# A change to a kernel

A Trainium2 kernel in raw Bass. Each change is traced through the code before it is run; then its result is given, and at the end why.

## The inputs

From the reference program:

~~~python
D_MODEL = 1024
BATCH = 1
SEQ = 512
DEPTH = 2
N_A_LAYERS = DEPTH // 2
N_B_LAYERS = DEPTH - N_A_LAYERS
SSM_GROUP = 16
SSM_GROUPS = D_MODEL // SSM_GROUP
SSM_STATE = 64
SSM_CHUNK = 128
DT_MIN = 1e-3
DT_MAX = 1e-1
HEAD_DIM = 64
N_HEADS = D_MODEL // HEAD_DIM
N_KV_HEADS = N_HEADS // 4
GQA_GROUP = N_HEADS // N_KV_HEADS
WINDOW = 128
ATTN_BLOCK = 128
ROPE_THETA = 500000.0
ROT_DIM = HEAD_DIM // 4
D_FF = 4 * D_MODEL
PLE_DIM = 256
RMS_EPS = 1e-6
NEG_INF = -1e30
RET_HEADS = 8
RET_DK = 64
RET_DV = 128
RET_CHUNK = 128
CONV_W = 1024
CONV_K = 3
MLA_HEADS = 8
MLA_NOPE = 128
MLA_ROPE = 64
MLA_DV = 128
Q_LORA = 384
KV_LORA = 256
ROPE_BASE = 10000.0
EPS = 1e-6
N_EVEN = (DEPTH + 1) // 2
N_ODD = DEPTH // 2
RET_QK = RET_HEADS * RET_DK
RET_V = RET_HEADS * RET_DV
EVEN_SPLITS = (RET_QK, RET_QK, RET_V, RET_V, CONV_W, CONV_W, CONV_W, CONV_W)
EVEN_IN = sum(EVEN_SPLITS)
EVEN_MIX = RET_V + CONV_W
MLA_QK = MLA_NOPE + MLA_ROPE
MLA_V = MLA_HEADS * MLA_DV
def setup_inputs(seed=0):
    out = dict(first_inputs(seed))
    for name, value in second_inputs(seed + 1).items():
        if name != "x":
            out[name + "_2"] = value
    return out
def setup_inputs(seed=0):
    import zlib
    import numpy as np
    out = dict(_drawn_inputs(seed))
    spreads = {}
    factors = {'norm_mix': 3.442,
     'ssm_lambda_re': 8.0,
     'kv_norm': 5.161,
     'attn_sinks': 3.323,
     'norm_ple': 8.0,
     'post_norm_2': 2.852,
     'even_conv_b_2': 8.0,
     'ret_gn_2': 5.016,
     'q_a_norm_2': 8.0,
     'kv_a_norm_2': 4.708}
    for name, (base, spread) in spreads.items():
        noise = np.random.default_rng([zlib.crc32(name.encode()), seed]).standard_normal(out[name].shape)
        drawn = base * np.exp(spread * noise) if base else spread * noise
        out[name] = __import__('jax').numpy.asarray(drawn.astype(out[name].dtype))
    for name, factor in factors.items():
        out[name] = (out[name] * factor).astype(out[name].dtype)
    return out
~~~

## The kernel

This version passes the check below. Parts that the changes do not touch are left out, as marked.

~~~python
from contextlib import ExitStack
import numpy as np
import concourse.bass as bass
from concourse import mybir
F32 = mybir.dt.float32
FR = mybir.dt.float32r
I32 = mybir.dt.int32
ALU = mybir.AluOpType
ACT = mybir.ActivationFunctionType
AX_X = mybir.AxisListType.X
P = 128
TOK = 512
D = 1024
KT = D // P
# ... lines 15 to 19 left out
GR, GH, NST = 64, 16, 64
ST = P // GH
NC = TOK // ST
LEVELS = 6
assert 2 ** LEVELS == NC
SG = 8
NSL = GR // SG
QUARTERS = 4
GQ = GR // QUARTERS
W8 = SG * P
HD, NKV, GQA, WIN = 64, 4, 4, 128
NB = TOK // P
RH, RDK = 8, 64
MH, MN, MR = 8, 128, 64
QL, KL = 384, 256
RING = 4
SLOTS = 4
# ... lines 37 to 45 left out
S0, SEG0, OUT0, NSTR, SEGS = {}, {}, {}, {}, {}
# ... lines 47 to 93 left out
def program(nc, a):
    with ExitStack() as top:
# ... lines 96 to 99 left out
        ps = top.enter_context(nc.psum_tensor("ps", [P, 8, 512], F32))
        NRM, SX, SY, SZ = 4, 5, 6, 7
# ... lines 102 to 104 left out
        with ExitStack() as s5:
# ... lines 106 to 114 left out
            dec = area(s5, "dec", [P, SG, NC])
# ... lines 116 to 122 left out
            tab = area(s5, "tab", [P, 26, GR])
# ... lines 124 to 139 left out
        rcos = area(main, "rcos", [P, TOK])
        rsin = area(main, "rsin", [P, TOK])
        ev = area(main, "ev", [P, 2, TOK])
        sg = area(main, "sg", [P, TOK])
        sq = area(main, "sq", [P, TOK])
# ... lines 145 to 148 left out
        X = {}
# ... lines 150 to 183 left out
        with ExitStack() as st:
            qn = area(st, "qn", [P, MH, TOK])
            kn = area(st, "kn", [P, MH, TOK])
            qr = area(st, "qr", [P, 4, TOK])
            kr = area(st, "kr", [P, TOK])
            v3 = area(st, "v3", [P, NB, D])
            cm = area(st, "cm", [P, TOK])
            sm3 = area(st, "sm3", [P, SLOTS, TOK])
# ... lines 192 to 201 left out
        evac = sem("evac")
# ... lines 203 to 212 left out
        rope_done = sem("rope_done")
        vt_ps = sem("vt_ps")
        vt_done = sem("vt_done")
# ... lines 216 to 223 left out
        c_ready = sem("c_ready")
# ... lines 225 to 236 left out
        def gain(name, m):
            return gp[:, GC[name].start + m:GC[name].start + m + 1]
# ... lines 239 to 244 left out
        def over(x, axis, n):
            x = x.unsqueeze(axis)
            shape = list(x.shape)
            shape[axis] = n
            return x.to_broadcast(shape)
# ... lines 250 to 261 left out
        def output_matrices(eng, ch, sl, scratch):
            gs = slice(sl * SG, (sl + 1) * SG)
# ... lines 264 to 268 left out
        def _(sp):
# ... lines 270 to 285 left out
            def change_over(dst, src, done):
                for b in range(2):
                    sp.dma_start(dst[64 * b:64 * b + 64, :], src[64 - 64 * b:128 - 64 * b, :]).then_inc(done, 16)
# ... lines 289 to 302 left out
            sp.dma_start(ev[:, :, :], a["p"][0, :, :, :]).then_inc(in_p, 16)
            sp.dma_start(h[:, :, :], a["xfm"]).then_inc(in_h, 16)
            sp.dma_start(rcos[:, :].bitcast(I32), a["pos"].partition_broadcast(P)).then_inc(in_pos, 16)
            def back(sl):
                sp.wait_ge(y_out[sl % 2], 16 * (sl // 2 + 1))
                for g in range(SG):
                    sp.dma_start(yfm[GH * g:GH * (g + 1), sl, :, :],
                                 ysc[sl, :, g * NC:(g + 1) * NC].rearrange("(t h) c -> h t c", h=GH)).then_inc(in_y[sl], 16)
# ... lines 311 to 327 left out
        def _(pool):
# ... lines 329 to 346 left out
            nc.gpsimd.tensor_tensor(u[:, :, :], u[:, :, :], gch[:, :].unsqueeze(2).to_broadcast([P, GR, NC]), ALU.mult).then_inc(u_gain, 1)
            scratch = G[:, :, :].rearrange("p b m -> p (b m)")
            for q in range(QUARTERS):
                gs = slice(q * GQ, (q + 1) * GQ)
                nc.gpsimd.memset(Wc[:, gs, 0:1], 1.0)
                ch.link(nc.gpsimd.memset(Wsn[:, gs, 0:1], 0.0))
                for k in range(LEVELS):
                    m = 2 ** k
                    w_r, w_i = (over(wt[:, k, b, gs], 2, m) for b in range(2))
                    s1, s2, s3, s4 = (scratch[:, b * 512:b * 512 + GQ * m].rearrange("p (g c) -> p g c", c=m) for b in range(4))
                    nc.gpsimd.tensor_tensor(s1, Wc[:, gs, 0:m], w_r, ALU.mult)
                    nc.gpsimd.tensor_tensor(s2, Wsn[:, gs, 0:m], w_i, ALU.mult)
                    nc.gpsimd.tensor_tensor(s3, Wc[:, gs, 0:m], w_i, ALU.mult)
                    ch.link(nc.gpsimd.tensor_tensor(s4, Wsn[:, gs, 0:m], w_r, ALU.mult))
                    nc.gpsimd.tensor_tensor(Wc[:, gs, m:2 * m], s1, s2, ALU.subtract)
                    last = nc.gpsimd.tensor_tensor(Wsn[:, gs, m:2 * m], s3, s4, ALU.add)
# ... lines 363 to 366 left out
            pool.wait_ge(c_ready, 1)
# ... lines 368 to 374 left out
        def _(act):
# ... lines 376 to 380 left out
            nc.scalar.activation(tab[:, 0, :], lam[:, 2, :], ACT.Exp).then_inc(tabs, 1)
            act.wait_ge(ang, 1)
            act.wait_ge(in_cst, 32)
            nc.scalar.activation(tab[:, 5, :], tab[:, 1, :], ACT.Exp)
            nc.scalar.activation(tab[:, 6, :], tab[:, 4, :], ACT.Sin)
            ch.link(nc.scalar.activation(tab[:, 7, :], tab[:, 4, :], ACT.Abs))
            nc.scalar.activation(tab[:, 8, :], tab[:, 7, :], ACT.Sin, bias=C("halfpi"), scale=-1.0).then_inc(tabs, 1)
            act.wait_ge(in_x, 16)
            nc.scalar.activation(S[:, :, :], u[:, :, :], ACT.Square).then_inc(sq_x, 1)
            act.wait_ge(ss_ps, 1)
            nc.scalar.activation(ssum[:, 1, :], ps[:, NRM, 0:NC], ACT.Sqrt, bias=eps, scale=1.0 / D).then_inc(std_x, 1)
            for sl in range(NSL):
                if sl:
                    act.wait_ge(v_ps, sl)
                for half in range(2):
                    act.wait_ge(et_ps, 2 * sl + half + 1)
                    nc.scalar.copy(ET[:, 4 * half:4 * half + 4, :], ps[:, 2 + half, :].rearrange("p (g n) -> p g n", g=4)).then_inc(et_sb, 1)
# ... lines 398 to 403 stand in the diff
                    slot, turn = t % RING, t // RING + 1
                act.wait_ge(raw_in[slot], 16 * turn)
                if not isinstance(seg, int) or seg > 0:
                    act.wait_ge(seg_done, seg)
                nc.scalar.activation(whi[:, slot, :], raw[:, slot, :], ACT.Copy).then_inc(hi_ready, 1)
            def ahead(name, l):
# ... lines 410 to 415 left out
            def answer(ins):
                ins.then_inc(to_dve, 1)
# ... lines 418 to 420 left out
            def high(dst, m, src, scale=None):
                if scale is None:
                    nc.scalar.activation(X[dst][0][:, m, :], src, ACT.Copy).then_inc(x_hi, 1)
                else:
                    nc.scalar.activation(X[dst][0][:, m, :], src, ACT.Copy, scale=scale).then_inc(x_hi, 1)
                xs[0] += 1
            def root(n):
                nrm[0] += 1
                act.wait_ge(nrm_ps, nrm[0])
                nc.scalar.activation(std[:, :], ps[:, NRM, :], ACT.Sqrt, bias=eps, scale=1.0 / n).then_inc(nrm_std, 1)
# ... lines 431 to 442 left out
            for k in range(2):
                high("C", k, ev[:, k, :])
            for m in range(KT):
                act.wait_ge(in_y[m], 16 * SG)
# ... lines 447 to 452 left out
            ch.link(nc.scalar.activation(rcos[:, :], rsin[:, :], ACT.Abs))
            nc.scalar.activation(rsin[:, :], rsin[:, :], ACT.Sin)
            answer(nc.scalar.activation(rcos[:, :], rcos[:, :], ACT.Sin, bias=C("halfpi"), scale=-1.0))
            for m in range(KT):
                ahead("glu", 2 * m)
                ahead("glu", 2 * m + 1)
                o = OUT0["glu"] + 2 * m
# ... lines 460 to 467 stand in the diff
                    name = f"{kind}{layer}_{c}"
                    if kind == "up":
                        dst = X["AC"[c % 2]][0]
                        with act.Fori(0, 8 // RING) as i:
                            for j in range(RING):
                                ahead_loop(name, i, j)
                                act.wait_ge(evac, OUT0[name] + RING * i + j + 1)
                                nc.scalar.activation(sg[:, :], ev[:, 0, :], ACT.Square)
                                nc.scalar.activation(dst[:, RING * i + j, :], ev[:, 0, :], ACT.Square).then_inc(x_hi, 1)
                        xs[0] += 8
                    elif c < CHUNKS - 1:
                        with act.Fori(0, 8 // RING) as i:
                            for j in range(RING):
                                ahead_loop(name, i, j)
                    else:
# ... lines 483 to 490 stand in the diff
                    ahead(f"gate{layer}", m)
                    act.wait_ge(evac, OUT0[f"gate{layer}"] + m + 1)
                    answer(nc.scalar.activation(sg[:, :], ev[:, 0, :], ACT.Sigmoid))
                    asked()
                    if layer == 0:
                        high("A", m, h[:, m, :], gain("kvn", m))
                        high("C", m, h[:, m, :], gain("mix1", m))
                    else:
                        high("C", m, h[:, m, :], finpre[:, m:m + 1])
                        nc.scalar.activation(cy[:, :], h[:, m, :], ACT.Square, scale=gain("fin", m))
                    answer(nc.scalar.activation(sq[:, :], h[:, m, :], ACT.Square))
# ... lines 502 to 508 left out
            for l in range(NSTR["kv"]):
# ... lines 510 to 512 left out
            for j in range(2):
                act.wait_ge(vt_ps, j + 1)
                nc.scalar.copy(v1[:, :, j * P:(j + 1) * P], ps[:, NRM, :].rearrange("p (n d) -> p n d", n=NB)).then_inc(vt_done, 1)
            act.dma_start(sq[:, :], a["p"][1, :, 0, :]).then_inc(in_p, 16)
            act.dma_start(acc[:, :], a["p"][1, :, 1, :]).then_inc(in_p, 16)
            def exp1(un):
                b, q0 = un // 2 % 2, 16 * (un % SLOTS)
                sink = gain("sink", un // 4 * 2 + b)
                asked()
                for n in range(2):
                    nc.scalar.activation(sm1[:, un % SLOTS, n, :], sm1[:, un % SLOTS, n, :], ACT.Exp, bias=cols[:, q0 + 4 + n:q0 + 5 + n],
                                         scale=float(HD) ** -0.5, accum_out=cols[:, q0 + 6 + n:q0 + 7 + n])
                answer(nc.scalar.activation(cols[:, q0 + 8:q0 + 10], cols[:, q0 + 4:q0 + 6], ACT.Exp, bias=sink))
            exp1(0)
            exp1(1)
            for un in range(U1):
# ... lines 529 to 531 left out
                nc.scalar.copy(pt1[:, un % 2, :], ps[:, 2 + un % 2, :]).then_inc(pt_ready, 1)
                if un % 4 == 1 and un > 4:
                    m = un // 4 - 1
                    act.wait_ge(o_ps, m + 1)
                    high("A", m, ps[:, SX + m % 2, :])
                if un % 4 == 2 and un // 4 + 2 < NSTR["q"]:
                    ahead("q", un // 4 + 2)
            act.wait_ge(o_ps, KT)
            high("A", KT - 1, ps[:, SX + (KT - 1) % 2, :])
            act.wait_ge(in_p, 48)
            for k in range(2):
                high("C", k, (sq, acc)[k][:, :])
# ... lines 544 to 551 stand in the diff
            gate(1)
            E0 = OUT0["even"]
            for l in range(2):
                ahead("even", l)
            root(D)
            nrm[0] += 1
            asked()
# ... lines 559 to 567 stand in the diff
                    value(2 + m - 1, v2, m - 1)
            value(2 + 7, v2, 7)
            for m in range(8):
                ahead("even", 16 + m)
                act.wait_ge(evac, E0 + 16 + m + 1)
                nc.scalar.activation(sgr[:, m, :], ev[:, m % 2, :], ACT.Silu).then_inc(silu_done, 1)
            def head_squares(hh):
                act.wait_ge(r_ps, hh + 1)
                nc.scalar.activation(sq[:, :], ps[:, (SZ, SY)[hh % 2], :], ACT.Square).then_inc(ssq_ready, 1)
            for t in range(8):
# ... lines 578 to 587 left out
                answer(nc.scalar.activation(cy[:, :], cu[:, 0:TOK], ACT.Identity, bias=gain("cb", t), scale=gain("cw", t)))
# ... lines 589 to 592 left out
                act.wait_ge(evac, E0 + 24 + 4 * t + 4)
                answer(nc.scalar.activation(sg[:, :], ev[:, 0, :], ACT.Silu))
# ... lines 595 to 600 left out
            def post(name):
                for m in range(KT):
                    for l in ((2 * m, 2 * m + 1) if name == "eout" else (m,)):
                        ahead(name, l)
                    act.wait_ge(evac, OUT0[name] + m + 1)
                    answer(nc.scalar.activation(sq[:, :], (ybuf if name == "eout" else ybuf3)[:, m, :], ACT.Square))
# ... lines 607 to 609 left out
            for m in range(KT):
# ... lines 611 to 613 left out
                nc.scalar.activation(squares[m % 2][:, :], h[:, m, :], ACT.Square)
                high("A", m, h[:, m, :], gain("pre1", m))
            root(D)
            O0 = OUT0["odd"]
            ahead("odd", 0)
            for m in range(5):
                ahead("odd", 1 + m)
                act.wait_ge(evac, O0 + 1 + m + 1)
                high("L", m, kn[:, m, :], gain("qa", m) if m < 3 else gain("kva", m - 3))
                answer(nc.scalar.activation(sq[:, :], kn[:, m, :], ACT.Square))
                if m == 2:
                    root(QL)
            for l in range(NSTR["qb"]):
                ahead("qb", l)
# ... lines 628 to 636 stand in the diff
                answer(nc.scalar.activation(sm3[:, un % SLOTS, 0:n], sm3[:, un % SLOTS, 0:n], ACT.Exp, bias=cols[:, q0 + 1:q0 + 2],
                                            scale=MSCALE, accum_out=cols[:, q0 + 2:q0 + 3]))
            def gates(m):
                act.wait_ge(evac, OUT0["mgate"] + m + 1)
                nc.scalar.activation(sg3[:, m, :], sg3[:, m, :], ACT.Silu).then_inc(silu_done, 1)
            exp3(0)
            exp3(1)
            for un in range(U3):
                n = (un % NB + 1) * P
# ... lines 646 to 648 left out
                nc.scalar.copy(ev[:, un % 2, 0:n], ps[:, 2 + un % 2, 0:n]).then_inc(pt_ready, 1)
                if un % NB == 0 and un:
                    gates(un // NB - 1)
                if un % NB == 1 and un > NB:
                    act.wait_ge(o_out, un // NB)
                    high("C", un // NB - 1, sg[:, :])
                if un % NB == 2:
                    ahead("mgate", un // NB)
            gates(MH - 1)
            act.wait_ge(o_out, MH)
            high("C", MH - 1, sg[:, :])
# ... lines 660 to 662 left out
        def _(pe):
# ... lines 664 to 675 left out
            nc.tensor.matmul(ps[:, NRM, 0:NC], blk[:, :], ssum[:, 0, :], start=True, stop=True).then_inc(ss_ps, 1)
            transpose_inputs(0)
            for sl in range(NSL):
                pe.wait_ge(c_ready, 1)
                for g in range(SG):
                    gg = sl * SG + g
# ... lines 682 to 717 left out
            def strip(name, l, j, x, xt, step=1, each=None):
                slot, bank = (S0[name] + j) % RING, (OUT0[name] + j) % RING
                pe.wait_ge(lo_ready, S0[name] + l + 1)
                pe.wait_ge(evac, OUT0[name] + l - RING + 1)
# ... lines 722 to 728 left out
            def strip_part(name, l, part, x):
                slot = (S0[name] + l) % RING
                if part == 0:
                    pe.wait_ge(lo_ready, S0[name] + l + 1)
                    pe.wait_ge(evac, OUT0[name] + l)
# ... lines 734 to 750 left out
            def short_strip(name, l, per, k_tiles, x, xt, x0=0):
                slot = (S0[name] + l) % RING
                pe.wait_ge(lo_ready, S0[name] + l + 1)
                for q in range(per):
                    o = OUT0[name] + per * l + q
                    if o >= RING:
                        pe.wait_ge(evac, o - RING + 1)
# ... lines 758 to 761 left out
            def norm(src=None, bank=NRM):
                nrm[0] += 1
                pe.wait_ge(ssq_ready, nrm[0])
                nc.tensor.matmul(ps[:, bank, :], C("ones"), acc[:, :] if src is None else src, start=True, stop=True).then_inc(nrm_ps, 1)
# ... lines 766 to 768 left out
                        strips(f"up{layer}_{c}", "B", XT[f"mlp{layer}"], between=None if c else norm)
                    else:
                        strips(f"down{layer}_{c}", "AC"[c % 2], XT[f"hid{layer}_{c}"])
                strips(f"gate{layer}", "B", XT[f"gate{layer}"], between=norm)
            def partners(n, perm, src, bank):
                nc.tensor.matmul(ps[:, bank, :], C(perm), src, start=True, stop=True).then_inc(rope_ps, 1)
            def transposes(src, bank, n=NB):
                for k in range(n):
                    last = nc.tensor.transpose(ps[:, bank, k * P:(k + 1) * P], src[:, k * P:(k + 1) * P], C("ident"))
                return last
# ... lines 779 to 784 left out
            pe.wait_ge(evac, OUT0["q"] + 1)
            partners(0, "perm1", kv1[:, 0, :], SX)
            partners(1, "perm1", kv1[:, 1, :], SY)
            for j in range(2):
                if j:
                    pe.wait_ge(vt_done, j)
                transposes(kv1[:, 2 + j, :], NRM).then_inc(vt_ps, 1)
            partners(2, "perm1", q1[:, 0, :], SZ)
            pe.wait_ge(vt_done, 2)
            for part in range(4):
                strip_part("q", 1, part, "C")
            def scores1(un):
                m, b, r = un // 4, un // 2 % 2, slice(64 * (un // 2 % 2), 64 * (un // 2 % 2) + 64)
                pe.wait_ge(rope_done, 3 + m)
# ... lines 799 to 805 left out
            def values1(un):
# ... lines 807 to 809 left out
                if un == 0:
                    pe.wait_ge(vt_done, 2)
# ... lines 812 to 825 left out
            for un in range(U1):
# ... lines 827 to 829 left out
                if un % 4 == 0 and m + 1 < KT:
                    pe.wait_ge(rope_done, 3 + m)
                    pe.wait_ge(evac, OUT0["q"] + m + 2)
# ... lines 833 to 855 left out
            for m in range(8):
                even(8 + m)
                if m >= 2:
                    pe.wait_ge(rope_done, 10 + m - 1)
                partners(10 + m, "perm2", (q2 if m < 4 else k2)[:, m % 4, :], SX + m % 2)
                if m:
                    pe.wait_ge(evac, OUT0["even"] + 8 + m)
                    if m > 1:
                        pe.wait_ge(vt_done, 2 + m - 1)
                    transposes(ev[:, (m - 1) % 2, :], SZ).then_inc(vt_ps, 1)
            pe.wait_ge(evac, OUT0["even"] + 16)
            pe.wait_ge(vt_done, 2 + 7)
            transposes(ev[:, 1, :], SZ).then_inc(vt_ps, 1)
# ... lines 869 to 871 left out
            pe.wait_ge(rope_done, 18)
            pe.wait_ge(vt_done, 10)
            def ret_scores(jp):
# ... lines 875 to 877 left out
                transposes(k2[:, jp, :], SX).then_inc(rk_ps, 1)
# ... lines 879 to 884 left out
            def ret_keys_values(jp):
                pe.wait_ge(rk_sb, jp + 1)
                for n in range(NB - 1):
                    for b in range(2):
                        hh = 2 * jp + b
                        last = nc.tensor.matmul(ps[64 * b:64 * b + 64, SX, n * P:(n + 1) * P], k2[:, jp, n * P + 64 * b:n * P + 64 * b + 64],
                                                v2[:, n, hh * P:(hh + 1) * P], start=True, stop=True)
                last.then_inc(rkv_ps, 1)
            def ret_out(jp, b):
# ... lines 894 to 896 left out
                for n in range(NB):
                    cc = slice(n * P, (n + 1) * P)
                    last = nc.tensor.matmul(ps[:, (SZ, SY)[b], cc], v2[:, n, hh * P:(hh + 1) * P], ev[:, 1, cc], start=True, stop=(n == 0))
                    if n:
                        last = nc.tensor.matmul(ps[:, (SZ, SY)[b], cc], acc[r, cc], q2[r, jp, cc], start=False, stop=True)
                last.then_inc(r_ps, 1)
            for l in range(32):
# ... lines 904 to 911 left out
                elif l % 8 == 4:
                    norm(sq[:, :])
                    ret_out(jp, 1)
                elif l % 8 == 5:
                    norm(sq[:, :])
            with pe.Fori(0, 2) as i:
                for j in range(8):
                    slot, bank = (S0["eout"] + j) % RING, (OUT0["eout"] + j // 2) % RING
                    pe.wait_ge(lo_ready, S0["eout"] + j + 1 + 8 * i)
                    if j % 2 == 0:
                        pe.wait_ge(evac, OUT0["eout"] + j // 2 - RING + 1 + 4 * i)
                    x, xt = ("A", XT["conv"]) if j % 2 == 0 else ("C", XT["ret"])
                    for k in range(KT):
                        if j < 2:
                            pe.wait_ge(x_lo, xt + k + 1)
                        last = product(slot, k, bank, X[x][0][:, k, :], X[x][1][:, k, :], j % 2 == 0 and k == 0, j % 2 == 1 and k == KT - 1)
                    last.then_inc(seg_done, 1)
            norm()
            for l in range(NSTR["odd"]):
                strip("odd", l, l, "A", XT["odd"], each=None if l else add_squares)
                if l == 1:
                    pe.wait_ge(evac, OUT0["odd"] + 1)
                    partners(18, "perm2", kr[:, :], SX)
                if l == 4:
                    norm()
            for l in range(NSTR["qb"]):
                short_strip("qb", l, 2, 3, "L", XT["lat"])
# ... lines 939 to 953 stand in the diff
                r = slice(64 * (hh % 2), 64 * (hh % 2) + 64)
                pe.wait_ge(rope_done, 19 + hh // 2 + 1)
                if un >= 2:
                    pe.wait_ge(sc_out, U1 + un - 1)
                keys, qs = (n + 1) * P, slice(n * P, (n + 1) * P)
                nc.tensor.matmul(ps[:, un % 2, 0:keys], qn[:, hh, qs], kn[:, hh, 0:keys], start=True, stop=False)
                nc.tensor.matmul(ps[:, un % 2, 0:keys], qr[r, hh // 2, qs], kr[r, 0:keys], start=False, stop=True).then_inc(sc_ps, 1)
            def values3(un):
                hh, n = un // NB, un % NB
                pe.wait_ge(pt_ready, U1 + un + 1)
                if un == 0:
                    pe.wait_ge(vt_done, 18)
                if n == 0 and hh >= 2:
                    pe.wait_ge(o_out, hh - 1)
                for kb in range(n + 1):
                    last = nc.tensor.matmul(ps[:, SX + hh % 2, n * P:(n + 1) * P], v3[:, kb, hh * P:(hh + 1) * P], ev[:, un % 2, kb * P:(kb + 1) * P],
                                            start=(kb == 0), stop=(kb == n))
                if n == NB - 1:
                    last.then_inc(o_ps, 1)
            for un in range(3):
                scores3(un)
            for un in range(U3):
                strip_part("mgate", un // 4, un % 4, "A")
                if un + 3 < U3:
                    scores3(un + 3)
                pe.wait_ge(p_ready, U1 + un + 1)
                if un >= 2:
                    pe.wait_ge(pt_ready, U1 + un - 1)
                transposes(sm3[:, un % SLOTS, :], 2 + un % 2, un % NB + 1).then_inc(pt_ps, 1)
# ... lines 983 to 988 left out
        def _(dve):
# ... lines 990 to 992 left out
            def t(k):
                return tab[:, k, :]
            dt, lr, th, y, r, mag, sn, cs, ar, ai, den, inv, nr, cr, ci, sci, nsci, t1, t2, m8 = (
# ... lines 996 to 1039 left out
            while m < ST:
                ab_r, ab_i = (over(pw[:, m, :], 1, m) for pw in (pwr, pwi))
# ... lines 1042 to 1045 left out
            ch.link(V.tensor_tensor(m8, mag, mag, ALU.mult))
            ch.link(V.tensor_tensor(m8, m8, m8, ALU.mult))
            ch.link(V.tensor_tensor(m8, m8, m8, ALU.mult))
            dve.wait_ge(sq_x, 1)
            V.tensor_reduce(ssum[:, 0, :], S[:, :, :].rearrange("p g c -> p c g"), AX_X, ALU.add).then_inc(ss_x, 1)
            dve.wait_ge(in_bc, 32)
            def per_group(x):
                return over(x, 2, GH)
            b1, b2 = by_group(bB[:, 0, :]), by_group(bB[:, 1, :])
            bb1, bb2, btg = by_group(bb[:, 0, :]), by_group(bb[:, 1, :]), by_group(bt[:, :])
            for o, x, z, s in ((bb1, b1, b2, sci), (bb2, b2, b1, nsci)):
# ... lines 1057 to 1064 stand in the diff
                gs = slice(sl * SG, (sl + 1) * SG)
# ... lines 1066 to 1072 stand in the diff
                V.tensor_tensor_scan(z2[:, :], dec[:, :, :].rearrange("p g c -> p (g c)"), z1[:, :], 0.0, ALU.mult, ALU.add).then_inc(z_ready, 1)
            def turn_back(sl):
                gs = slice(sl * SG, (sl + 1) * SG)
                dve.wait_ge(z_ready, sl + 1)
                V.tensor_tensor(gc(z1[:, :]), Wc[:, gs, :], gc(z2[:, :]), ALU.mult)
                dve.wait_ge(zp, 32 * (sl + 1))
                ch.link(V.tensor_tensor(gc(z3[:, :]), Wsn[:, gs, :], gc(zsw), ALU.mult))
                V.tensor_tensor(S[:, gs, 1:NC], gc(z1[:, :])[:, :, 0:NC - 1], gc(z3[:, :])[:, :, 0:NC - 1], ALU.subtract).then_inc(s_ready, 1)
                dve.wait_ge(s_ready, sl + 1)
            def inputs(sl):
                gs = slice(sl * SG, (sl + 1) * SG)
# ... lines 1084 to 1088 left out
                matrices(V, ch, E[:, sl % 2, :, :].rearrange("p g n -> p (g n)"), bt[:, :], pwr, spi, 0, bb1, bb2, gs, ALU.add).then_inc(e_ready, 1)
# ... lines 1090 to 1100 left out
            V.tensor_tensor(u[:, :, :], u[:, :, :], over(ssum[:, 2, :], 1, GR), ALU.mult).then_inc(u_ready, 1)
# ... lines 1102 to 1123 left out
            def answered():
                given[0] += 1
                dve.wait_ge(to_dve, given[0])
            def out_ready(name, o, ends=1):
                dve.wait_ge(seg_done, SEG0[name] + ends * (o + 1))
            def bank(name, o):
                return ps[:, (OUT0[name] + o) % RING, :]
            def low(dst, m, src, g=None):
                xs[0] += 1
                dve.wait_ge(x_hi, xs[0])
                hi, lo = X[dst][0][:, m, :].bitcast(F32), X[dst][1][:, m, :]
                if g is None:
                    V.tensor_tensor(lo, src, hi, ALU.subtract).then_inc(x_lo, 1)
                else:
                    V.scalar_tensor_tensor(lo, src, g, hi, ALU.mult, ALU.subtract).then_inc(x_lo, 1)
# ... lines 1139 to 1142 left out
            def add_square(last):
                dve.wait_ge(acc_add, adds[0])
                V.tensor_tensor(acc[:, :], acc[:, :], sq[:, :], ALU.add).then_inc(ssq_ready if last else acc_add, 1)
                adds[0] += not last
            def root(dst=rstd):
                nrm[0] += 1
                dve.wait_ge(nrm_std, nrm[0])
                ch.link(V.reciprocal(dst[:, :], std[:, :]))
            def scaled(name, o, dst, ends=1, at=None, by=None):
                out_ready(name, o, ends)
                V.tensor_tensor(dst, bank(name, o) if at is None else ps[:, at, :], (rstd if by is None else by)[:, :], ALU.mult).then_inc(evac, 1)
            def rotate(n, src, dst, part_bank, cos, sin, s1, s2):
                V.tensor_tensor(s1, src, cos, ALU.mult)
                dve.wait_ge(rope_ps, n + 1)
                ch.link(V.tensor_tensor(s2, part_bank, sin, ALU.mult))
                V.tensor_tensor(dst, s1, s2, ALU.add).then_inc(rope_done, 1)
            dve.wait_ge(in_p, 16)
            for k in range(2):
                low("C", k, ev[:, k, :])
            for m in range(KT):
                out_ready("proj0", m)
                V.tensor_copy(ple[:, m, :], bank("proj0", m)).then_inc(evac, 1)
# ... lines 1165 to 1168 left out
            dve.wait_ge(in_pos, 16)
            ch.link(V.tensor_copy(rsin[:, :], rcos[:, :].bitcast(I32)))
            ch.link(V.tensor_scalar(rsin[:, :], rsin[:, :], C("inv"), None, ALU.mult))
            reduce_angle(rsin[:, :], rcos[:, :])
            ask(V.tensor_scalar(rsin[:, :], rsin[:, :], -PI_IN, PI_IN, ALU.max, ALU.min))
            answered()
# ... lines 1175 to 1187 stand in the diff
                    dve.wait_ge(to_act, asks[0])
            def mlp(layer):
                root()
                for kind, c in (("up", 0), ("up", 1), ("down", 0), ("up", 2), ("down", 1), ("up", 3), ("down", 2), ("down", 3)):
                    name = f"{kind}{layer}_{c}"
                    if kind == "up":
                        x = X["AC"[c % 2]]
                        with dve.Fori(0, 8 // RING) as i:
                            for j in range(RING):
                                o = RING * i + j
                                dve.wait_ge(seg_done, SEG0[name] + o + 1)
                                V.scalar_tensor_tensor(ev[:, 0, :], bank(name, j), 0.0, rstd[:, :], ALU.max, ALU.mult).then_inc(evac, 1)
                                dve.wait_ge(x_hi, xs[0] + o + 1)
                                V.tensor_tensor(x[1][:, o, :], sg[:, :], x[0][:, o, :].bitcast(F32), ALU.subtract).then_inc(x_lo, 1)
                        xs[0] += 8
                    elif c < CHUNKS - 1:
                        with dve.Fori(0, 8 // RING) as i:
                            for j in range(RING):
                                o = RING * i + j
                                dve.wait_ge(seg_done, SEG0[name] + o + 1)
                                V.tensor_tensor(h[:, o, :], bank(name, j), h[:, o, :], ALU.add).then_inc(evac, 1)
                    else:
                        dve.wait_ge(evac, OUT0[name])
                        start_sum()
                        for m in range(KT):
                            out_ready(name, m)
# ... lines 1214 to 1219 stand in the diff
                if layer == 1:
                    ch.link(V.tensor_tensor(finpre, gp[:, GC["fin"]], gp[:, GC["pre0"]], ALU.mult))
                root()
                start_sum()
                if layer == 1:
                    ch.link(V.memset(acc2, 0.0))
                def finish(m):
                    if layer == 0:
                        low("A", m, h[:, m, :], gain("kvn", m))
                        low("C", m, h[:, m, :], gain("mix1", m))
                        answered()
                        add_square(m == KT - 1)
                    else:
                        low("C", m, h[:, m, :], finpre[:, m:m + 1])
                        answered()
                        add_square(m == KT - 1)
                        last = V.tensor_tensor(acc2, acc2, cy[:, :], ALU.add)
# ... lines 1237 to 1240 left out
                for m in range(KT + 1):
                    if m < KT:
                        scaled(name, m, ev[:, 0, :])
                    if m:
                        finish(m - 1)
                    if m < KT:
                        answered()
                        ch.link(V.tensor_tensor(ev[:, 1, :], sg[:, :], ple[:, m, :], ALU.mult))
                        ask(V.tensor_tensor(h[:, m, :], h[:, m, :], ev[:, 1, :], ALU.add))
# ... lines 1250 to 1255 left out
            for o in range(4):
                scaled("kv", o, kv1[:, o, :])
            scaled("q", 0, q1[:, 0, :])
            dve.wait_ge(evac, OUT0["q"] + 1)
            dve.wait_ge(in_a1, 32)
            rc, rs = rope1[:, 0, :], rope1[:, 1, :]
            for j in range(2):
                rotate(j, kv1[:, j, :], k1[:, j, P:], ps[:, SX + j, :], rc, rs, ev[:, 0, :], ev[:, 1, :])
                dve.wait_ge(rope_done, j + 1)
            def rotate_q(m):
                rotate(2 + m, q1[:, m, :], q1[:, m, :], ps[:, SZ, :], rc, rs, ev[:, 0, :], ev[:, 1, :])
            def masked_max(un):
                q0 = 16 * (un % SLOTS)
# ... lines 1269 to 1271 left out
                V.tensor_tensor(sm1[:, un % SLOTS, :, :], ps[:, un % 2, :].rearrange("p (n k) -> p n k", n=2), msk, ALU.add).then_inc(sc_out, 1)
                dve.wait_ge(sc_out, un + 1)
                ch.link(V.tensor_reduce(mx, sm1[:, un % SLOTS, :, :], AX_X, ALU.max))
                ch.link(V.tensor_scalar(mm, mx, float(HD) ** -0.5, gain("sink", un // 4 * 2 + un // 2 % 2), ALU.mult, ALU.max))
                ask(V.tensor_scalar(ng, mm, -1.0, None, ALU.mult))
            def normed(un):
                q0 = 16 * (un % SLOTS)
                rsum, es, dn, rc_ = (cols[:, q0 + k:q0 + k + 2] for k in (6, 8, 10, 12))
                answered()
                ch.link(V.tensor_tensor(dn, rsum, es, ALU.add))
                ch.link(V.reciprocal(rc_, dn))
                V.tensor_scalar(sm1[:, un % SLOTS, 0, :], sm1[:, un % SLOTS, 0, :], rc_[:, 0:1], None, ALU.mult)
                V.tensor_scalar(sm1[:, un % SLOTS, 1, :], sm1[:, un % SLOTS, 1, :], rc_[:, 1:2], None, ALU.mult).then_inc(p_ready, 1)
            rotate_q(0)
            scaled("q", 1, q1[:, 1, :], at=NRM)
            masked_max(0)
            masked_max(1)
            for un in range(U1):
                if un % 4 == 1 and un // 4 + 1 < KT:
                    dve.wait_ge(rope_done, 3 + un // 4)
                    rotate_q(un // 4 + 1)
                if un + 2 < U1:
                    if un + 2 >= SLOTS:
                        dve.wait_ge(pt_ps, un + 3 - SLOTS)
                    masked_max(un + 2)
                normed(un)
                if un % 4 == 2 and un > 4:
                    low("A", un // 4 - 1, ps[:, SX + (un // 4 - 1) % 2, :])
                if un % 4 == 3 and un // 4 + 2 < KT:
                    scaled("q", un // 4 + 2, q1[:, un // 4 + 2, :], at=NRM)
            low("A", KT - 1, ps[:, SX + (KT - 1) % 2, :])
            dve.wait_ge(in_p, 48)
            for k in range(2):
                low("C", k, (sq, acc)[k][:, :])
            dve.wait_ge(x_lo, xs[0])
            start_sum()
            for m in range(KT):
                out_ready("wo", m)
# ... lines 1310 to 1315 stand in the diff
                V.tensor_copy(ple[:, o, :], bank("proj1", o)).then_inc(evac, 1)
            mlp(1)
            gate(1)
            root()
            nrm[0] += 1
            dve.wait_ge(nrm_ps, nrm[0])
            ch.link(V.tensor_tensor(sq[:, :], ps[:, SX, :], rstd[:, :], ALU.mult))
            V.tensor_copy(sgr[:, KT - 1, :], rstd[:, :])
            ask(V.tensor_tensor(sq[:, :], sq[:, :], rstd[:, :], ALU.mult))
            dve.wait_ge(nrm_std, nrm[0])
            ch.link(V.reciprocal(sq[:, :], std[:, :]))
            ch.link(V.tensor_tensor(rstd[:, :], rstd[:, :], sq[:, :], ALU.mult))
            for o in range(8):
                scaled("even", o, (q2 if o < 4 else k2)[:, o % 4, :])
            for m in range(KT):
                last = V.scalar_tensor_tensor(h[:, m, :], h[:, m, :], gain("fin", m), sgr[:, KT - 1, :], ALU.mult, ALU.mult)
            ch.link(last)
            V.memset(cu[:, 0:2], 0.0)
            for m in range(8):
                if m >= 2:
                    dve.wait_ge(vt_ps, 2 + m - 1)
                scaled("even", 8 + m, ev[:, m % 2, :])
                qk = (q2 if m < 4 else k2)[:, m % 4, :]
                if m == 0:
                    dve.wait_ge(evac, OUT0["even"] + 8)
                rotate(10 + m, qk, qk, ps[:, SX + m % 2, :], rcos[:, :], rsin[:, :], acc[:, :], cy[:, :])
                dve.wait_ge(rope_done, 10 + m + 1)
            for m in range(8):
                if m < 2:
                    dve.wait_ge(vt_ps, 2 + 7 + m)
                else:
                    dve.wait_ge(silu_done, m - 1)
                scaled("even", 16 + m, ev[:, m % 2, :])
            dve.wait_ge(silu_done, 8)
            E0 = OUT0["even"]
            dve.wait_ge(in_rt, 32)
            def by_chunk(x):
                return x.rearrange("p (n k) -> p n k", n=NB)
            def masked_scores(jp, b):
# ... lines 1355 to 1357 left out
                V.tensor_tensor(by_chunk(ev[:, 1, :]), by_chunk(ps[:, (SZ, SY)[b], :]), over(rmask[:, hh, :], 1, NB), ALU.mult).then_inc(rs_sb, 1)
            def decayed(jp):
                dve.wait_ge(rk_ps, jp + 1)
                dve.wait_ge(rs_ps, 2 * jp + 2)
                for b in range(2):
                    cc = slice(64 * b, 64 * b + 64)
                    last = V.tensor_scalar(by_chunk(k2[:, jp, :])[:, :, cc], by_chunk(ps[:, SX, :])[:, :, cc],
# ... lines 1365 to 1368 left out
            def states(jp):
# ... lines 1370 to 1372 left out
                for n in range(2, NB):
                    last = V.scalar_tensor_tensor(acc[:, n * P:(n + 1) * P], acc[:, (n - 1) * P:n * P], gam,
# ... lines 1375 to 1378 left out
            def head_out(jp, b):
# ... lines 1380 to 1384 left out
                V.scalar_tensor_tensor(sgr[:, hh, :], std[:, :], gain("gn", hh), sgr[:, hh, :], ALU.mult, ALU.mult).then_inc(r_out, 1)
            for k in range(8):
# ... lines 1387 to 1389 left out
                dve.wait_ge(evac, E0 + o + 2)
# ... lines 1391 to 1407 left out
                ask(V.tensor_tensor(cy[:, :], cy[:, :], sg[:, :], ALU.mult))
                dve.wait_ge(to_act, asks[0])
                low("A", k, cy[:, :])
# ... lines 1411 to 1413 left out
            for hh in range(RH):
                low("C", hh, sgr[:, hh, :])
            def post(name, buf, g, ends):
                start_sum()
                for m in range(KT):
                    out_ready(name, m, ends)
                    V.tensor_copy(buf[:, m, :], bank(name, m)).then_inc(evac, 1)
                    answered()
                    add_square(m == KT - 1)
                root()
                for m in range(KT + 1):
                    if m < KT:
# ... lines 1426 to 1429 left out
                        ch.link(V.scalar_tensor_tensor(ev[:, m % 2, :], buf[:, m, :], gain(g, m), rstd[:, :], ALU.mult, ALU.mult))
                        last = V.tensor_tensor(h[:, m, :], h[:, m, :], ev[:, m % 2, :], ALU.add)
# ... lines 1432 to 1435 left out
                    if m and name == "eout":
                        dve.wait_ge(to_act, asks[0] - (m < KT))
                        low("A", m - 1, h[:, m - 1, :], gain("pre1", m - 1))
            post("eout", ybuf, "post0", 2)
            root()
            scaled("odd", 0, kr[:, :])
            start_sum()
            for m in range(5):
                scaled("odd", 1 + m, kn[:, m, :])
                answered()
                add_square(m in (2, 4))
                low("L", m, kn[:, m, :], gain("qa", m) if m < 3 else gain("kva", m - 3))
                if m == 1:
                    rotate(18, kr[:, :], kr[:, :], ps[:, SX, :], rcos[:, :], rsin[:, :], ev[:, 0, :], ev[:, 1, :])
                if m == 2:
                    dve.wait_ge(nrm_ps, nrm[0] + 1)
                    start_sum()
            dve.wait_ge(rope_done, 19)
            root(sg)
            for o in range(12):
# ... lines 1456 to 1471 stand in the diff
                dve.wait_ge(sc_ps, U1 + un + 1)
                V.tensor_tensor(sm3[:, un % SLOTS, 0:n], ps[:, un % 2, 0:n], cm[:, TOK - n:TOK], ALU.add).then_inc(sc_out, 1)
                dve.wait_ge(sc_out, U1 + un + 1)
                ch.link(V.tensor_reduce(cols[:, q0:q0 + 1], sm3[:, un % SLOTS, 0:n], AX_X, ALU.max))
                ask(V.tensor_scalar(cols[:, q0 + 1:q0 + 2], cols[:, q0:q0 + 1], -MSCALE, None, ALU.mult))
            def normed3(un):
                n, q0 = (un % NB + 1) * P, 8 * (un % SLOTS)
                answered()
                ch.link(V.reciprocal(cols[:, q0 + 3:q0 + 4], cols[:, q0 + 2:q0 + 3]))
                V.tensor_scalar(sm3[:, un % SLOTS, 0:n], sm3[:, un % SLOTS, 0:n], cols[:, q0 + 3:q0 + 4], None, ALU.mult).then_inc(p_ready, 1)
            def gated(hh):
                dve.wait_ge(o_ps, KT + hh + 1)
                dve.wait_ge(silu_done, 8 + hh + 1)
                V.tensor_tensor(sg[:, :], ps[:, SX + hh % 2, :], sg3[:, hh, :], ALU.mult).then_inc(o_out, 1)
            masked_max3(0)
            masked_max3(1)
            for un in range(U3):
                if un + 2 < U3:
                    if un + 2 >= SLOTS:
                        dve.wait_ge(pt_ps, U1 + un + 3 - SLOTS)
                    masked_max3(un + 2)
                normed3(un)
                if un % NB == 1 and un > NB:
                    gated(un // NB - 1)
                if un % NB == 2 and un > NB:
                    low("C", un // NB - 1, sg[:, :])
                if un % NB == NB - 1:
                    scaled("mgate", un // NB, sg3[:, un // NB, :], at=NRM)
            gated(MH - 1)
            dve.wait_ge(o_out, MH)
            low("C", MH - 1, sg[:, :])
# ... lines 1503 to 1505 left out
def constants():
# ... lines 1507 to 1516 left out
    cst[:, CC["perm1"]], cst[:, CC["perm2"]] = m1, m2
# ... lines 1518 to 1552 left out
def layouts(v):
# ... lines 1554 to 1578 left out
    kvb = v["w_kvb_2"][0].reshape(KL, MH, 2 * P)
# ... lines 1580 to 1616 left out
~~~

## The check

Each version is built for the chip and then run in the instruction-level simulator with its race detector on. The run must end, and the outputs must be finite and agree with the reference within bounds. A version can fail by a data race, a semaphore race, a deadlock, NaN or inf, wrong values, a read of memory that it has not written, or a refusal by the build. The simulator fills memory that was never written with NaN and refuses most reads of bytes that still belong to an earlier tile.

## Change 1, to the kernel above

~~~diff
--- before.py
+++ after.py
@@ -398,6 +398,9 @@
                 act.wait_ge(v_ps, sl + 1)
                 if sl:
                     act.wait_ge(z_ready, sl)
+                else:
+                    act.wait_ge(c_ready, 1)
+                nc.scalar.copy(dec[:, :, 1:NC], over(tab[:, 20, sl * SG:(sl + 1) * SG], 2, NC - 1))
                 nc.scalar.copy(vsb[:, :], ps[:, SX, :]).then_inc(v_sb, 1)
             def split_strip(t, seg, slot=None, turn=None):
                 if slot is None:
@@ -460,8 +463,8 @@
                 act.wait_ge(seg_done, SEG0["glu"] + 2 * m + 1)
                 answer(nc.scalar.activation(sg[:, :], ps[:, o % RING, :], ACT.Sigmoid))
                 asked()
-                nc.scalar.activation(sq[:, :], h[:, m, :], ACT.Square)
                 high("B", m, h[:, m, :], gain("mlp0", m))
+                answer(nc.scalar.activation(sq[:, :], h[:, m, :], ACT.Square))
             def mlp(layer):
                 root(D)
                 for kind, c in (("up", 0), ("up", 1), ("down", 0), ("up", 2), ("down", 1), ("up", 3), ("down", 2), ("down", 3)):
@@ -483,8 +486,8 @@
                         for m in range(KT):
                             ahead(name, m)
                             act.wait_ge(evac, OUT0[name] + m + 1)
-                            nc.scalar.activation(sq[:, :], h[:, m, :], ACT.Square)
                             high("B", m, h[:, m, :], gain(f"ple{layer}", m))
+                            answer(nc.scalar.activation(sq[:, :], h[:, m, :], ACT.Square))
             def gate(layer):
                 root(D)
                 for m in range(KT):
@@ -544,8 +547,8 @@
             for m in range(KT):
                 ahead("wo", m)
                 act.wait_ge(evac, OUT0["wo"] + m + 1)
-                nc.scalar.activation(sq[:, :], h[:, m, :], ACT.Square)
                 high("B", m, h[:, m, :], gain("mlp1", m))
+                answer(nc.scalar.activation(sq[:, :], h[:, m, :], ACT.Square))
             for l in range(2):
                 ahead("proj1", l)
             mlp(1)
@@ -559,9 +562,9 @@
             nc.scalar.activation(std[:, :], sq[:, :], ACT.Sqrt, bias=eps, scale=1.0 / D).then_inc(nrm_std, 1)
             for l in range(2, 8):
                 ahead("even", l)
-            def value(n, dst, m):
+            def value(n, dst, m, bank=SZ):
                 act.wait_ge(vt_ps, n + 1)
-                nc.scalar.copy(dst[:, :, m * P:(m + 1) * P], ps[:, SZ, :].rearrange("p (n d) -> p n d", n=NB)).then_inc(vt_done, 1)
+                nc.scalar.copy(dst[:, :, m * P:(m + 1) * P], ps[:, bank, :].rearrange("p (n d) -> p n d", n=NB)).then_inc(vt_done, 1)
             for m in range(8):
                 ahead("even", 8 + m)
                 if m:
@@ -628,9 +631,8 @@
             root(KL)
             for l in range(NSTR["kvb"]):
                 ahead("kvb", l)
-                if l >= 2:
-                    for m in range(4 * (l - 2), 4 * (l - 1)):
-                        value(10 + m, v3, m)
+            for m in range(8):
+                value(10 + m, v3, m, (SZ, NRM)[m % 2])
             def exp3(un):
                 n, q0 = (un % NB + 1) * P, 8 * (un % SLOTS)
                 asked()
@@ -939,15 +941,17 @@
             norm()
             for l in range(NSTR["kvb"]):
                 short_strip("kvb", l, 4, 2, "L", XT["lat"], 3)
+                pe.wait_ge(evac, OUT0["kvb"])
                 if l >= 2:
-                    for m in range(4 * (l - 2), 4 * (l - 1)):
-                        pe.wait_ge(evac, OUT0["kvb"] + 8 + m + 1)
-                        pe.wait_ge(vt_done, 10 + m)
-                        transposes(ev[:, m % 2, :], SZ).then_inc(vt_ps, 1)
-            for m in range(4):
-                if m >= 1:
-                    pe.wait_ge(rope_done, 18 + m)
-                partners(19 + m, "perm2", qr[:, m, :], SX + m % 2)
+                    pe.wait_ge(rope_done, 18 + l)
+                partners(19 + l, "perm2", qr[:, l, :], SX + l % 2)
+            for m in range(8):
+                pe.wait_ge(evac, OUT0["kvb"] + 8 + m + 1)
+                if m >= 2:
+                    pe.wait_ge(vt_done, 10 + m - 1)
+                else:
+                    pe.wait_ge(vt_done, 10)
+                transposes(sm3[:, m % SLOTS, :], (SZ, NRM)[m % 2]).then_inc(vt_ps, 1)
             pe.wait_ge(evac, OUT0["mgate"])
             def scores3(un):
                 hh, n = un // NB, un % NB
@@ -1057,8 +1061,8 @@
                 V.tensor_tensor(o, x, per_group(cr), ALU.mult)
                 ch.link(V.tensor_tensor(btg, z, per_group(s), ALU.mult))
                 ch.link(V.tensor_tensor(o, o, btg, ALU.add))
+            V.memset(dec[:, :, 0:1], 0.0)
             V.tensor_scalar(bC[:, 0, :], bC[:, 0, :], C("sgn"), None, ALU.mult).then_inc(c_ready, 1)
-            V.memset(dec[:, :, 0:1], 0.0)
             def gc(x):
                 return x.rearrange("p (g c) -> p g c", g=SG)
             def scan(sl):
@@ -1066,7 +1070,6 @@
                 dve.wait_ge(v_sb, sl + 1)
                 dve.wait_ge(w_ready, QUARTERS * sl // NSL + 1)
                 V.tensor_tensor(gc(z1[:, :]), Wc[:, gs, :], gc(vsb[:, :]), ALU.mult)
-                V.tensor_copy(dec[:, :, 1:NC], over(m8[:, gs], 2, NC - 1))
                 dve.wait_ge(vp, 32 * (sl + 1))
                 ch.link(V.tensor_tensor(gc(z2[:, :]), Wsn[:, gs, :], gc(vsw), ALU.mult))
                 ch.link(V.tensor_tensor(z1[:, :], z1[:, :], z2[:, :], ALU.add))
@@ -1175,13 +1178,14 @@
             start_sum()
             dve.wait_ge(in_h, 16)
             for m in range(KT + 1):
+                if m:
+                    low("B", m - 1, h[:, m - 1, :], gain("mlp0", m - 1))
+                    answered()
+                    add_square(m == KT)
                 if m < KT:
                     answered()
                     out_ready("glu", 2 * m + 1)
                     V.tensor_tensor(ev[:, 0, :], bank("glu", 2 * m + 1), sg[:, :], ALU.mult).then_inc(evac, 2)
-                if m:
-                    low("B", m - 1, h[:, m - 1, :], gain("mlp0", m - 1))
-                    add_square(m == KT)
                 if m < KT:
                     dve.wait_ge(evac, OUT0["glu"] + 2 * m + 2)
                     ask(V.tensor_tensor(h[:, m, :], h[:, m, :], ev[:, 0, :], ALU.add))
@@ -1214,6 +1218,7 @@
                             V.tensor_tensor(h[:, m, :], bank(name, m), h[:, m, :], ALU.add).then_inc(evac, 1)
                             dve.wait_ge(evac, OUT0[name] + m + 1)
                             low("B", m, h[:, m, :], gain(f"ple{layer}", m))
+                            answered()
                             add_square(m == KT - 1)
             def gate(layer):
                 name = f"gate{layer}"
@@ -1310,6 +1315,7 @@
                 V.tensor_tensor(h[:, m, :], bank("wo", m), h[:, m, :], ALU.add).then_inc(evac, 1)
                 dve.wait_ge(evac, OUT0["wo"] + m + 1)
                 low("B", m, h[:, m, :], gain("mlp1", m))
+                answered()
                 add_square(m == KT - 1)
             for o in range(8):
                 out_ready("proj1", o)
@@ -1456,16 +1462,19 @@
                 scaled("qb", o, qn[:, o, :] if o < 8 else qr[:, o - 8, :], by=sg)
             root(sq)
             dve.wait_ge(x_lo, xs[0])
-            for o in range(8):
-                scaled("kvb", o, kn[:, o, :], by=sq)
-            for m in range(8):
-                if m >= 2:
-                    dve.wait_ge(vt_ps, 10 + m - 1)
-                scaled("kvb", 8 + m, ev[:, m % 2, :], by=sq)
+            for l in range(NSTR["kvb"]):
+                for q in range(4):
+                    o = 4 * l + q
+                    if o < 8:
+                        scaled("kvb", o, kn[:, o, :], by=sq)
+                    else:
+                        if o >= 8 + SLOTS:
+                            dve.wait_ge(vt_ps, 10 + o - 8 - SLOTS + 1)
+                        scaled("kvb", o, sm3[:, o % SLOTS, :], by=sq)
+                rotate(19 + l, qr[:, l, :], qr[:, l, :], ps[:, SX + l % 2, :], rcos[:, :], rsin[:, :], ev[:, 0, :], ev[:, 1, :])
+                dve.wait_ge(rope_done, 20 + l)
             dve.wait_ge(evac, OUT0["mgate"])
-            for m in range(4):
-                rotate(19 + m, qr[:, m, :], qr[:, m, :], ps[:, SX + m % 2, :], rcos[:, :], rsin[:, :], sq[:, :], sg[:, :])
-                dve.wait_ge(rope_done, 20 + m)
+            dve.wait_ge(vt_ps, 18)
             dve.wait_ge(in_cm, 16)
             def masked_max3(un):
                 n, q0 = (un % NB + 1) * P, 8 * (un % SLOTS)
~~~

### Trace

1. The hunks in order.
   - ACT, scan section: writes dec[:, :, 1:NC] from tab row 20. Adds a wait c_ready 1 at sl 0.
   - ACT, glu, last down and wo: the square into sq moves after high("B") and now increments to_dve.
   - ACT `value`: takes a bank.
   - ACT, kvb: all four `ahead` calls come first, then eight values from banks SZ (7) and NRM (4).
   - PE, kvb: partners(19+l) inside the strip loop into SX/SY, then eight transposes of sm3 slots into SZ/NRM.
   - DVE: the memset of dec moves before c_ready and the dec copy is removed. Three `answered()` are added, and the glu loop is reordered.
   - DVE, kvb: values go to sm3 slots, rotations are interleaved with scratch ev, and a wait vt_ps 18 is added.

2. Is tab row 20 m8? The printed ACT lines use rows 0 (dt), 1, 4, 5 (mag), 6 (sn), 7 (abs) and 8 (cs). The names with row 7 skipped give dt 0, lr 1, th 2, y 3, r 4, mag 5, sn 6, cs 8, and so on to t1 18, t2 19, m8 20. The index tuple itself is left out, but this count agrees. Shapes: NC = 512/8 = 64, so dec[:, :, 1:64] is [128, 8, 63], and the broadcast of [128, 8] is [128, 8, 63].

3. dec ordering. At sl 0, ACT waits c_ready 1, incremented after the linked m8 squarings. At sl 3, ACT waits z_ready 3, which the scan of sl 2 increments on completion, so the old dec has been read. The last trip waits z_ready 7. The scan's DVE waits v_sb sl+1, carried by the vsb copy right behind the dec copy on ACT. ACT is a strict FIFO with completion-attached increments, per the Trainium skill's PSUM page. The memset covers column 0 only and sits ahead of several linked DVE instructions. Could c_ready hang ACT? PE already waits c_ready before it produces the v products, and DVE reaches that inc without any v_sb. This closes.

4. glu handshake. ACT per m: answer(sigmoid), asked, high, answer(square). DVE m=0 takes answer 1. At m=1 it does low 0, takes answer 2, add_square, then answer 3 for sigmoid 1. At m=8 it takes answer 16. Sixteen against sixteen. Can square m+1 overwrite sq early? ACT first passes asked() m+1, and that ask is issued on DVE after add_square(m). Closed.

5. Last down strip and wo: ACT waits evac OUT0+m+1, then high, then answer. DVE does low, answered, add_square. Square m+1 needs evac OUT0+m+2, incremented by a DVE add behind add_square(m). Counts are 8 and 8 in each place. The Fori branches contain no answer. Closed.

6. PE and DVE through kvb: is there a cycle? NSTR["kvb"] is 4 strips of 4 outputs. Strip 0 runs, then `pe.wait_ge(evac, OUT0["kvb"])` means that all qb outputs, qr included, are written. DVE's rotate 18 stands before those, so SX is free. partners(19) gives rope_ps 20, and DVE takes outputs 0..3 and rotates. Strip 2 is followed by rope_done 20 and strip 3 by rope_done 21, both reached by DVE after outputs 3 and 7. The last matmul group of strip 3 (output 15) needs evac OUT0+12, that is outputs 0..11, and none of these waits on vt_ps. Output 12 waits vt_ps 11, given by transpose 0 after partners(22), and PE can get there. Output 15 waits vt_ps 14 (transpose 3), which needs vt_done 12 from ACT's second value. ACT's last kvb `ahead` can need at most seg_done of strips that PE finishes. No cycle.

7. Slots and scratch. Output 12 overwrites sm3 slot 0 after transpose 0 completed, and output 15 slot 3 after transpose 3. rotate uses ev, so sq (the reciprocal held for `by=sq`) survives. Successive rotates are separated by the rope_done wait. masked_max3(0) writes slot 0 after vt_ps 18, when all sm3 reads are over. Who owned sm3's bytes before? The earlier stacks are left out, though kn, beside it, is already written in the odd phase.

8. Banks SZ and NRM inside the transposes. m=0 and m=1 wait vt_done 10. m=2 waits 11, which is value 10 done with SZ. m=3 waits 12, freeing NRM. m=7 waits 16, value 15 done with NRM. NRM at m=1: its norm was read by ACT's root(KL) before nrm_std, before any kvb output. Closed within the loop.

9. Who releases NRM after m=7? value(17) is ACT's `nc.scalar.copy(..., ps[:, bank, :]...)` with bank NRM, started at vt_ps 18 and ending with vt_done 18. The next writer of NRM is mgate: DVE reads it with `scaled("mgate", ..., at=NRM)`, and PE fills it by `strip_part("mgate", 0, 0, "A")` at un = 0. PE's waits between transposes m=7 and that write:
   - `pe.wait_ge(evac, OUT0["mgate"])`: DVE finished all kvb outputs. Output 15 depends on transpose 3, not on value 17.
   - scores3(0..2): rope_done 20 is from DVE. At un 2, sc_out ≥ U1+1 comes from masked_max3(0).
   - masked_max3(0) follows `dve.wait_ge(vt_ps, 18)`, PE's own transpose count, not ACT's copy. It takes no answer from ACT. The first `answered()` is in normed3(0), and p_ready U1+1 is waited on by PE only after strip_part.
   - part 0 waits lo_ready and evac OUT0["mgate"]+0. The split behind lo_ready must come from an ACT `ahead("kvb", ...)`: the first mgate `ahead` is at un 2, too late for PE's un 0, and all kvb calls now stand before the values.
   - `pe.wait_ge(vt_done, 18)` stands only in values3(0), later than strip_part(mgate, 0, 0).

10. Could the left-out lines of strip_part hold the wait? For q, the code puts `pe.wait_ge(vt_done, 2)` outside, just before `strip_part("q", 1, part, "C")`, after transposes into the same NRM. The helper therefore seems not to wait on vt_done. Nothing printed orders ACT's read in value(17) before PE's write. Per the Trainium skill's PSUM page, a TensorE write and a ScalarE read of one bank and quadrant must be kept apart by a semaphore. SZ has no such trouble, since the mgate phase uses SX and SY for outputs.

11. Weighing. The dec move, the answer counts, the kvb chain and the sm3 slots close. The one fault is the last NRM transpose, read by ACT while PE may start the mgate product in that bank. The ordering is missing on every schedule, so the race detector should report it. Values would probably be right when ACT wins. The forecast is a data race on PSUM bank 4.

Verdict before the run: it fails with a data race (chance of passing: 8 in 100).

### Result

The version failed with a data race.

~~~text
PsumBankConflict: PSUM bank conflict (core 0): PE WRITE(ps) and the earlier Activation READ(ps) both use PSUM bank 4, partitions 0-31, and nothing orders them: the earlier instruction is Activation instruction #861 and engine PE is only synchronized with Activation instructions through #859.
Prior Instruction I-2756 : ACT TensorCopy wait:S[vt_ps]>=18 out=[dt.float32@v3_set+896:[[4096, 128], [1024, 4], [1, 128]]] in=[dt.float32@ps_set+2048:[[4096, 128], [1, 512]]]  update:S[vt_done]++1
Current Instruction I-9820 :  PE Matmult wait:S[evac]>=294 out=[dt.float32@ps_set+2048:[[4096, 128], [1, 512]]] in=[dt.float32r@Ah_set:[[4096, 128], [1, 512]], dt.float32r@whi_set:[[4096, 128], [1, 128]]] start_tensor_calc=True stop_tensor_calc=False tile_size=(128, 128) tile_position=(0, 0) 
~~~

## Trying a fix

Step 9 found this. Bank 4 is NRM, Activation #861 (I-2756, waiting vt_ps 18) is value(17), and I-9820 is the first mgate product. PE's last vt_done wait, 16 before transpose m=7, fits the #859 in the message; the repair must supply vt_done 18 before that product.

~~~diff
--- before.py
+++ after.py
@@ -954,4 +954,5 @@
                 transposes(sm3[:, m % SLOTS, :], (SZ, NRM)[m % 2]).then_inc(vt_ps, 1)
             pe.wait_ge(evac, OUT0["mgate"])
+            pe.wait_ge(vt_done, 18)
             def scores3(un):
                 hh, n = un // NB, un % NB
~~~

Ten earlier values plus eight here make vt_done 18, so PE starts mgate only after both last copies. The wait cannot close a cycle: value(16) and value(17) need only the eight transposes already issued and precede exp3 on ACT. SZ is covered too. The remaining risk is a later fault hidden by this one, in the sm3 slots, or values outside the bounds; the slots looked ordered when recounted. Chance of passing: 89 in 100.

The patched version passed the check.

The run bears out step 9: with PE held at vt_done 18, the check found no other fault. The patched version was not run on a chip. The patch cures the fault and keeps all of change 1. It gives up the overlap of scores3(0..2) with ACT's last copies, because the wait stands ahead of them; just before the mgate loop would do. The wait in `values3` is now redundant.

## Why change 1 failed

The deciding rule is in the Trainium skill's PSUM page: accesses by two engines to one bank and quadrant need a semaphore between them.

In the kernel before change 1 all these values used SZ, so the late wait in `values3` protected v3, and no mgate product met an unread bank.

On a chip, an overlap raises a collision error and spoils the read, and a PE write that came first would replace v3's source.

The trace in hindsight. The forecast was right, and by the right cause. Step 9 decided it, by listing PE's waits up to the first mgate product. Recounted and holding: vt_done 16 at m = 7, evac OUT0+12 for output 15, vt_ps 11 and 14 for outputs 12 and 15, and sixteen glu answers. Step 2 rested on a left-out index tuple, step 7 on left-out stacks, and steps 9 and 10 on the left-out bodies of `ahead` and `strip_part`; the message settles the doubt about `strip_part`. The patched version keeps the ACT dec copy from row 20, the new answers, the sm3 slots and the kvb order, and its pass supports steps 2 to 8, though it tested none of these hunks alone.

To carry over. When a staging read is spread over a second PSUM bank, find the next writer of that bank and check that its write is ordered after the last reader's completion, by its engine's own wait or by a chain of waits through other engines; a wait placed for the copied data may come too late for the bank.
